# A change to a kernel

A Trainium2 kernel in raw Bass. Each change is traced through the code before it is run; then its result is given, and at the end why.

## The inputs

From the reference program:

~~~python
D_MODEL = 1024
BATCH = 1
SEQ = 1024
DEPTH = 2
CHUNK = 64
HEAD_DIM = 64
N_HEADS = D_MODEL // HEAD_DIM
A_BLOCK = 128
A_GROUP_CH = 128
A_WIDTH = D_MODEL
A_GROUPS = A_WIDTH // A_GROUP_CH
B_HEADS = N_HEADS
IDX_HEADS = 8
IDX_DIM = 64
TOPK_MAX = 256
Q_BLOCK = 128
C_HEADS = N_HEADS
C_KV_HEADS = N_HEADS // 8
WINDOW = 128
WINDOW_CHUNKS = WINDOW // CHUNK
N_BUCKETS = 32
MAX_DISTANCE = 128
D_FF = 4 * D_MODEL
EPS = 1e-6
N_EVEN = (DEPTH + 1) // 2
N_ODD = DEPTH // 2
EVEN_IN_WIDTHS = (A_WIDTH, A_WIDTH, B_HEADS * HEAD_DIM, HEAD_DIM, HEAD_DIM,
                  IDX_HEADS * IDX_DIM, IDX_DIM, IDX_HEADS)
EVEN_OUT_WIDTH = A_WIDTH + B_HEADS * HEAD_DIM
ODD_IN_WIDTH = C_HEADS * HEAD_DIM + 2 * C_KV_HEADS * HEAD_DIM
kernel_name = "hybrid_streaming_gmlp_dsa_swa_block"
_drawn_inputs = setup_inputs
def setup_inputs(seed: int = 0) -> dict:
    key = jax.random.key(seed)
    ks = jax.random.split(key, 16)
    f32 = jnp.float32
    nrm = lambda k, shape, scale: jax.random.normal(k, shape, f32) * scale
    return {
        "x": nrm(ks[0], (BATCH, SEQ, D_MODEL), 1.0),
        "rel_bias": nrm(ks[1], (N_BUCKETS, N_HEADS), 0.5),
        "norm_g": 1.0 + nrm(ks[2], (DEPTH, 4, D_MODEL), 0.05),
        "ffn_w1": nrm(ks[3], (DEPTH, D_MODEL, D_FF), D_MODEL ** -0.5),
        "ffn_w2": nrm(ks[4], (DEPTH, D_FF, D_MODEL), D_FF ** -0.5),
        "ab_w_in": nrm(ks[5], (N_EVEN, D_MODEL, sum(EVEN_IN_WIDTHS)), D_MODEL ** -0.5),
        "ab_w_out": nrm(ks[6], (N_EVEN, EVEN_OUT_WIDTH, D_MODEL), EVEN_OUT_WIDTH ** -0.5),
        "a_w_s": nrm(ks[7], (N_EVEN, A_GROUPS, A_BLOCK, A_BLOCK), A_BLOCK ** -0.5),
        "a_b_s": 1.0 + nrm(ks[8], (N_EVEN, A_GROUPS, A_BLOCK), 0.01),
        "a_ln_g": 1.0 + nrm(ks[9], (N_EVEN, A_WIDTH), 0.05),
        "a_ln_b": nrm(ks[10], (N_EVEN, A_WIDTH), 0.02),
        "c_w_in": nrm(ks[11], (N_ODD, D_MODEL, ODD_IN_WIDTH), D_MODEL ** -0.5),
        "c_w_out": nrm(ks[12], (N_ODD, C_HEADS * HEAD_DIM, D_MODEL), (C_HEADS * HEAD_DIM) ** -0.5),
        "c_sinks": nrm(ks[13], (N_ODD, C_HEADS), 1.0),
    }
def setup_inputs(seed=0):
    import zlib
    import numpy as np
    out = dict(_drawn_inputs(seed))
    spreads = {}
    factors = {}
    for name, (base, spread) in spreads.items():
        noise = np.random.default_rng([zlib.crc32(name.encode()), seed]).standard_normal(out[name].shape)
        drawn = base * np.exp(spread * noise) if base else spread * noise
        out[name] = __import__('jax').numpy.asarray(drawn.astype(out[name].dtype))
    for name, factor in factors.items():
        out[name] = (out[name] * factor).astype(out[name].dtype)
    return out
~~~

## The kernel

This version passes the check below. Parts that the changes do not touch are left out, as marked.

~~~python
import math
import numpy as np
import concourse.bass as bass
from concourse import mybir
F32 = mybir.dt.float32
F32R = mybir.dt.float32r
ALU = mybir.AluOpType
ACT = mybir.ActivationFunctionType
P = 128
T = 1024
D = 1024
FF = 4 * D
# ... lines 13 to 17 left out
NB = T // P
KT = D // P
# ... lines 20 to 26 left out
BASE_KB = 16512
# ... lines 28 to 31 left out
N_P0 = 6
T_AV = N_P0
T_Q = T_AV + 8
# ... lines 35 to 45 stand in the diff
A_Q = A_SM + 6
A_U = A_Q + 16
A_N1 = A_U + 16
A_F0 = A_N1 + 16
A_N2 = A_F0 + 64
A_P1 = A_N2 + 16
A_SM1 = A_P1 + 20
A_N3 = A_SM1 + 2
A_F1 = A_N3 + 16
B_AV = 0
# ... lines 56 to 64 stand in the diff
KEYS0 = [b + 1 for b in range(NB)]
WIDTH1 = [P if b == 0 else P + CHUNK for b in range(NB)]
T_BASE1 = [2 * g - (g + NB - 1) // NB for g in range(HG * NB + 1)]
# ... lines 68 to 71 left out
CREDIT = 8
# ... lines 73 to 85 left out
FILL = [fill_steps(0), fill_steps(1)]
FILL_TAIL = [range(32, 32), range(47, 48)]
def mask_off(b):
# ... lines 89 to 103 stand in the diff
    gcol = const("gain_cols", [P, 4, KT])
    ones = const("ones", [P, P])
    ones_r = const("ones_r", [33, P], F32R)
# ... lines 107 to 132 left out
    wraw = at("w_raw", [P, 4, 1024], F32, 8 * K)
    whl = at("w_split", [P, 4, 2, 1024], F32R, 24 * K)
    XT0 = 56 * K
    D0 = 120 * K
    xt = at("xn_T", [P, 2, 2, KT, 512], F32R, XT0)
    xn = at("xn", [P, 2, KT, 512], F32, XT0 + 32 * K)
    hid = at("hidden", [P, 4, 2, T], F32R, D0)
    xin = at("x_in", [P, 4, D], F32, D0)
    acc = at("acc", [P, NB, D], F32, D0 + 32 * K)
    rl2 = at("relu_h", [P, 2, 512], F32, D0 + 64 * K)
# ... lines 143 to 148 stand in the diff
    rl = at("relu_scores", [P, 2, T], F32, D0 + 58 * K)
    vT = at("v_T", [HD, T], F32, D0 + 58 * K)
# ... lines 151 to 193 left out
    part = at("part_sum", [P, 2, 512], F32, D0 + 76 * K)
# ... lines 195 to 198 left out
    ps = nc.alloc_psum_tensor("ps", [P, 8, 512], F32)
    hd = nc.dram_tensor("h_scratch", (T, D), F32, kind="Internal").ap()
# ... lines 201 to 207 left out
    def S(name):
        return nc.alloc_semaphore(name)
    passed = {nc.vector.engine: S("passed_v"), nc.gpsimd.engine: S("passed_p"), nc.tensor.engine: S("passed_t")}
    w_raw = [S(f"w_raw{i}") for i in range(4)]
    w_hi, w_lo = S("w_hi"), S("w_lo")
    a_full, a_free = S("a_full"), S("a_free")
    b_full, b_free = S("b_full"), S("b_free")
# ... lines 215 to 257 left out
    fp_ld = [S("first_part_ld0"), S("first_part_ld1")]
    od_ld = [S(f"half_sum_ld{t}") for t in range(NB)]
# ... lines 260 to 265 stand in the diff
        return A_NORM[s] + 12 * th + kt
    def tile_done(n):
        for s, t0 in ((0, 0), (1, T_F0), (2, T_P1), (3, T_F1)):
            if t0 <= n < t0 + 4:
                return a_full, first_pos(s, n - t0, 1) + 1
        for k, t0 in ((0, T_F0), (1, T_P1), (2, T_F1)):
            if t0 - 4 <= n < t0:
                j = n - (t0 - 4)
                return (u_done, 3 * k + j + 1) if j < 3 else (b_full, B_DONE[k + 1])
        if n < T_AV:
            return a_full, A_P0 + 2 * (n + 1)
        if n < T_Q:
            return b_full, B_AV + 8 * ((n - T_AV) // 2 + 1)
        if n < T_U:
            return a_full, A_Q + 2 * (n - T_Q + 1)
        if n < T_O0:
            return a_full, A_U + 2 * (n - T_U + 1)
        if n < T_O0 + 8:
            return fo_full, 16 * ((n - T_O0) // 4 + 1)
# ... lines 285 to 298 stand in the diff
        if n0 >= T_END:
            return
        act.wait_ge(w_raw[n0 % 4], 16 * (n0 // 4 + 1) + 32 * i)
        if n0 >= 4:
            sem, count = tile_done(n0 - 4)
            act.wait_ge(sem, count + i * (steps[0] if sem is a_full else steps[1]))
        nc.scalar.activation(whl[:, n0 % 4, 0, :], wraw[:, n0 % 4, :], ACT.Copy).then_inc(w_hi, 1)
    def split_lo(pool, n0, i=0):
        if n0 >= T_END:
            return
        pool.wait_ge(w_hi, n0 + 1 + 8 * i)
        nc.gpsimd.tensor_tensor(whl[:, n0 % 4, 1, :], wraw[:, n0 % 4, :],
                                whl[:, n0 % 4, 0, :].bitcast(F32), ALU.subtract).then_inc(w_lo, 1)
    w1v = w1.rearrange("l (k p) c -> l p k c", p=P)
# ... lines 313 to 315 left out
    def load_tile(sp, n0, src, i=0):
        if n0 >= 4:
            sp.wait_ge(w_lo, n0 - 3 + 8 * i)
        dst = wraw[:, n0 % 4, :]
        if len(src.shape) == 3:
            dst = dst.rearrange("p (k m) -> p k m", k=KT)
        sp.dma_start(dst, src).then_inc(w_raw[n0 % 4], 16)
    def tile_src(n):
        if n < T_AV:
            c = [COL_K, COL_IQ, COL_IQ + 128, COL_IQ + 256, COL_IQ + 384, COL_IKW][n]
            return inv[:, :, c:c + P]
        if n < T_Q:
            return inv[:, :, COL_V + P * (n - T_AV):COL_V + P * (n - T_AV + 1)]
        if n < T_U:
            return inv[:, :, COL_Q + P * (n - T_Q):COL_Q + P * (n - T_Q + 1)]
        if n < T_O0:
            return inv[:, :, COL_U + P * (n - T_U):COL_U + P * (n - T_U + 1)]
        if n < T_F0:
            return w_out[P * (n - T_O0):P * (n - T_O0 + 1), :]
        if T_P1 <= n < T_O1:
            c = ([8, 9] + list(range(8)))[n - T_P1] * P
            return cinv[:, :, c:c + P]
# ... lines 338 to 345 stand in the diff
    def project_tile(pe, n0, na0, i=0, m0=0):
        pe.wait_ge(w_lo, n0 + 1 + 8 * i)
        for th in range(2):
# ... lines 349 to 355 stand in the diff
                ready(kt)
            hi = whl[:, s, 0, kt * P + m0:(kt + 1) * P]
            lo = whl[:, s, 1, kt * P + m0:(kt + 1) * P]
            xh = xt[:, th, 0, kt, :]
            xl = xt[:, th, 1, kt, :]
            mm(o, hi, xh, kt == 0, False)
            mm(o, hi, xl, False, False)
            last = mm(o, lo, xh, False, kt == KT - 1)
        last.then_inc(a_full, 1)
    def project_first(pe, s):
        for th in range(2):
            if th:
                transpose_xn(pe, s, 1, 0, KT)
            for j in range(4):
                if th == 0:
                    pe.wait_ge(w_lo, FIRST[s] + j + 1)
                f = first_pos(s, j, th)
                pe.wait_ge(a_free, f - 3)
                project_half(FIRST[s] + j, f, th,
                             ready=None if j else lambda kt: pe.wait_ge(a_free, trans_pos(s, th, kt) + 1))
    def down_chunk(pe, n0, nb0, units, i=0):
        pe.wait_ge(w_lo, n0 + 2 + 8 * i)
        for t in range(NB):
            for half in range(2):
                f = nb0 + 2 * t + half
                pe.wait_ge(b_free, f - 3 + 32 * i)
                o = ps[:, 4 + f % 4, :]
                for j in range(2):
                    sh = hid[:, units[j], 0, t * P:(t + 1) * P]
                    sl = hid[:, units[j], 1, t * P:(t + 1) * P]
                    wh = whl[:, (n0 + j) % 4, 0, half * 512:(half + 1) * 512]
                    wl = whl[:, (n0 + j) % 4, 1, half * 512:(half + 1) * 512]
                    mm(o, sh, wh, j == 0, False)
                    mm(o, sh, wl, False, False)
                    last = mm(o, sl, wh, False, j == 1)
                last.then_inc(b_full, 1)
    def down_unit(n0, f, t, half, j, start, stop):
        o = ps[:, 4 + f % 4, :]
        sh = hid[:, j, 0, t * P:(t + 1) * P]
        sl = hid[:, j, 1, t * P:(t + 1) * P]
# ... lines 396 to 400 left out
    def down_last(pe, n0, s, late_units):
        nb0 = B_DONE[s] - 16
        pe.wait_ge(w_lo, n0 + 2)
        for t in range(2):
            for half in range(2):
                f = nb0 + 2 * t + half
                pe.wait_ge(b_free, f - 3)
                for j in range(2):
                    down_unit(n0, f, t, half, j, j == 0, False)
        late_units(0)
        for j in range(2, 4):
            pe.wait_ge(w_lo, n0 + j + 1)
            for t in range(2):
                for half in range(2):
                    f = nb0 + 2 * t + half
                    last = down_unit(n0, f, t, half, j, False, j == 3)
                    if j == 3:
                        last.then_inc(b_full, 1)
        late_units(1)
        for t in range(2, NB - 1):
            for half in range(2):
                f = nb0 + 2 * t + half
                pe.wait_ge(b_free, f - 3)
                for j in range(4):
                    last = down_unit(n0, f, t, half, j, j == 0, j == 3)
                last.then_inc(b_full, 1)
        if s < 4:
            transpose_xn(pe, s, 0, 0, 4)
        f = nb0 + 2 * (NB - 1)
        pe.wait_ge(b_free, f - 2)
        for j in range(4):
            for half in range(2):
                last = down_unit(n0, f + half, NB - 1, half, j, j == 0, j == 3)
                if j == 3:
                    last.then_inc(b_full, 1)
                elif half:
                    last.then_inc(u_done, 1)
            if s < 4 and j == 1:
                transpose_xn(pe, s, 0, 4, KT)
    def transpose_xn(pe, s, th, k0, k1):
        pe.wait_ge(n_x, 8 * s + 4 * (th + 1))
        for kt in range(k0, k1):
            f = trans_pos(s, th, kt)
            if f >= 4:
                pe.wait_ge(a_free, f - 3)
# ... lines 446 to 448 left out
            last.then_inc(a_full, 1)
    def looped(eng, n, body, peel):
        if n - peel > 0:
            with eng.Fori(0, n - peel, 1) as i:
# ... lines 453 to 460 stand in the diff
            sp.dma_start(dst, x[t * P:(t + 1) * P, :]).then_inc(h_ld[t], 16)
        for t in range(4):
            load_x(t)
        load_tile(sp, 0, tile_src(0))
        load_tile(sp, 1, tile_src(1))
        load_x(4)
        load_x(5)
        load_tile(sp, 2, tile_src(2))
# ... lines 469 to 477 left out
        sp.dma_start(gb[:], bcast(row, 1024)).then_inc(gb_ld, 16)
    def sp_norm(sp, s):
# ... lines 480 to 486 stand in the diff
        for t in range(4):
            load_h(t)
        for t in range(NB):
# ... lines 490 to 492 left out
            dst = out if s == 4 else hd
            sp.dma_start(dst[t * P:(t + 1) * P, :], acc[:, t, :]).then_inc(h_st, 16)
    def bcast(row, n):
        return bass.AP(row.tensor, row.offset, [[0, P], [1, n]])
    def sp_attn(sp, layer):
# ... lines 498 to 504 left out
        def od_tile(k):
            t, half = divmod(k % 16, 2)
            return od[t * P:(t + 1) * P, half * 512:(half + 1) * 512]
        def after_fill(k):
# ... lines 509 to 514 left out
            sp.dma_start(od_tile(k), part[:, k % 2, :]).then_inc(fo_sp[k % 2], 16)
# ... lines 516 to 518 left out
        def spill(i, b):
# ... lines 520 to 523 left out
            first = (2 * i if layer else 2 * i + 8) * 2
# ... lines 525 to 531 left out
        for i in range(HG):
            for b in range(NB):
# ... lines 534 to 550 left out
                if not layer and (i, b) == (2, 1):
                    for n in range(T_O0 + 8, T_O0 + 12):
                        load_tile(sp, n, tile_src(n))
# ... lines 554 to 556 left out
                    for t in range(4):
                        sp.dma_start(half_sum[:, t, :], od[t * P:(t + 1) * P, :]).then_inc(od_ld[t], 16)
    def toeplitz(l, h, n):
# ... lines 560 to 574 stand in the diff
                sp.dma_start(hid[:, 2 * (c % 2) + k, :, cols].bitcast(F32), catd[2 * c + k, :, :, cols]).then_inc(sem, 16)
    def load_units(sp, c):
        sp.dma_start(hid[:, 2 * (c % 2):2 * (c % 2) + 2].bitcast(F32).rearrange("p k l t -> p k (l t)"),
                     catd[2 * c:2 * c + 2].rearrange("k p l t -> p k (l t)")).then_inc(cat_ld[c % 2], 16)
    def sp_out(sp, L):
        first = L["first"]
        if first == 2:
            sp.wait_ge(fo_free, 48)
        for c in range(first, L["chunks"]):
            if c >= first + 2:
                sp.wait_ge(b_full, L["bo"] + 16 * (c - first - 1))
# ... lines 586 to 589 left out
            if c == first and first == 4:
                for t in range(4, NB):
                    sp.dma_start(acc[:, t, :], od[t * P:(t + 1) * P, :]).then_inc(od_ld[t], 16)
# ... lines 593 to 596 left out
    def sp_program(sp):
        def load_gain(g):
            sl = gb[:, 256 * (g % 4):256 * (g % 4) + 256]
            sp.dma_start(sl[:, 0:P], bcast(ln_g[g * P:(g + 1) * P], P)).then_inc(lg_ld[g % 4], 16)
            sp.dma_start(sl[:, P:2 * P], bcast(ln_b[g * P:(g + 1) * P], P)).then_inc(lg_ld[g % 4], 16)
        sp_start(sp)
        sp.wait_ge(a_free, trans_pos(0, 1, KT - 1) + 1)
# ... lines 604 to 606 left out
        sp.wait_ge(a_free, A_Q)
# ... lines 608 to 623 left out
        for g in range(GROUPS):
# ... lines 625 to 628 left out
            if g == GROUPS - 1:
                sp.wait_ge(a_full, A_U + 16)
# ... lines 631 to 664 left out
        m, th = divmod(f, 2)
# ... lines 666 to 673 left out
    def pool_program(pool):
# ... lines 675 to 693 left out
        def gains(g):
            vg = gv[:, :, g * P:(g + 1) * P]
            sl = gb[:, 256 * (g % 4):256 * (g % 4) + 256]
# ... lines 697 to 736 left out
        for n in range(T_P1, T_O1):
# ... lines 738 to 748 left out
            if n == T_P1 + 6:
                pool.wait_ge(at_ld, 32)
                for hg in range(HG):
                    rows = bias1[:, 4 * hg:4 * hg + 4, :]
# ... lines 753 to 758 left out
    def pool_attn0(pool):
# ... lines 760 to 762 left out
        def mask_bias(g):
# ... lines 764 to 770 left out
            nc.gpsimd.tensor_tensor(mb[:, g % 2, :, 0:wn], bias[:, 4 * (g // NB):4 * (g // NB) + 4, 2 * P - wn:2 * P],
                                    m.unsqueeze(1).to_broadcast([P, 4, wn]), ALU.add).then_inc(mb_ok, 1)
# ... lines 773 to 778 left out
        for g in range(HG * NB):
# ... lines 780 to 787 left out
            nc.gpsimd.tensor_tensor(osb[0:HD, s, :], osb[0:HD, s, :], ohl[:, s, 0, :].bitcast(F32), ALU.subtract).then_inc(o_rest, 1)
            pool.wait_ge(o_rest, g + 1)
            nc.gpsimd.tensor_tensor(ohl[:, s, 1, :], osb[0:HD, s, :], olo[:, s, :], ALU.add).then_inc(ol_ok, 1)
            pool.wait_ge(ol_ok, g + 1)
            if i % 2 and b >= NB - 2:
# ... lines 793 to 795 left out
                pool.wait_ge(w_lo, n + 2)
    def pool_attn1(pool):
        pool.wait_ge(w_lo, T_O1 + 4)
        for g in range(HG * NB):
# ... lines 800 to 808 left out
            nc.gpsimd.tensor_tensor(osb1[0:HD, s, :], osb1[0:HD, s, :], ohl1[:, s, 0, :].bitcast(F32), ALU.subtract).then_inc(s1_rest, 1)
            pool.wait_ge(s1_rest, g + 1)
            nc.gpsimd.tensor_tensor(ohl1[:, s, 1, :], osb1[0:HD, s, :], olo1[:, s, :], ALU.add).then_inc(s1_ok, 1)
    def pool_norm(pool, s):
        for j in range(LOOK):
            split_lo(pool, FIRST[s] + j)
    def pool_out(pool, L):
# ... lines 816 to 826 stand in the diff
            chain[0] += 1
            ins.then_inc(a_ch, 1)
# ... lines 829 to 834 left out
        def square_a(t, s):
            act.wait_ge(b_free, B_DONE[s] - 16 + 2 * t + 2)
# ... lines 837 to 850 left out
        def xn_high(s, th, k0, k1):
            for kt in range(k0, k1):
                f = trans_pos(s, th, kt)
                act.wait_ge(a_full, f + 1)
# ... lines 855 to 1070 left out
    def act_attn0(act):
# ... lines 1072 to 1088 left out
        for g in range(HG * NB):
# ... lines 1090 to 1105 left out
            nc.scalar.activation(rec[:, g % 2, :], ps[:, 4 + (X0[g] + g + KEYS0[b]) % 2, :], ACT.Copy).then_inc(d_free, 1)
# ... lines 1107 to 1116 left out
    def act_attn1(act):
# ... lines 1118 to 1130 left out
        for g in range(HG * NB):
            s = g % 2
            q = T_BASE1[g]
            if g % NB:
                act.wait_ge(t1_full, q + 1)
                act.wait_ge(o1_full, g - 1)
                nc.scalar.activation(pS1[0:HD, s, :], ps[0:HD, 4 + q % 2, :], ACT.Copy).then_inc(t1_hi, 1)
# ... lines 1138 to 1141 left out
            nc.scalar.activation(pL1[:, s, 0, :], ps[:, 4 + q % 2, :], ACT.Copy).then_inc(t1_hi, 1)
# ... lines 1143 to 1148 left out
            nc.scalar.activation(rec1[:, s, :], ps[:, 3, :], ACT.Copy).then_inc(d1_free, 1)
            if g + 5 < HG * NB:
                load_q(act, qst1, g + 5, g + 5)
    def act_out(act, L):
        for n in range(L["tf"] - 4, L["tf"]):
            split_hi(act, n)
    def act_ffn(act, L):
        sn = L["stage"]
        def relu_square(f, k, j, th, i=0):
            s = k % 2
            act.wait_ge(a_full, f + 1 + 8 * i)
            act.wait_ge(f_lo, CREDIT + k - 1 + 8 * i)
            nc.scalar.activation(rl2[:, s, :], ps[:, f % 4, :], ACT.Relu).then_inc(a_free, 1)
# ... lines 1162 to 1178 stand in the diff
        for kt in range(KT):
            f = trans_pos(sn, 1, kt)
            act.wait_ge(a_full, f + 1)
            nc.scalar.activation(xt[:, 1, 0, kt, :], ps[:, f % 4, :], ACT.Identity,
                                 scale=gcol[:, sn, kt:kt + 1]).then_inc(a_hi, 1)
        for j in range(4):
# ... lines 1185 to 1195 stand in the diff
            chain[0] += 1
            ins.then_inc(v_ch, 1)
            dve.wait_ge(v_ch, chain[0])
        def rstd(rs, sd, ss):
            link(nc.vector.reciprocal(rs[:], sd[:]))
            link(nc.vector.tensor_scalar(nw1[:], ss[:], 1.0 / D, EPS, ALU.mult, ALU.add))
            link(nc.vector.tensor_tensor(nw2[:], rs[:], rs[:], ALU.mult))
            link(nc.vector.tensor_tensor(nw2[:], nw2[:], nw1[:], ALU.mult))
# ... lines 1204 to 1215 left out
        def scale_x(s, t, src):
            nc.vector.tensor_scalar(xn[:, t // 4, :, (t % 4) * P:(t % 4 + 1) * P], src.rearrange("p (k m) -> p k m", k=KT),
                                    rsb[:, t:t + 1], None, ALU.mult).then_inc(n_x, 1)
        def last_chunk_and_norm(s):
# ... lines 1220 to 1228 left out
            def y(t):
                nc.vector.scalar_tensor_tensor(acc[:, t, :], acc[:, t, :], rsa[:, t:t + 1], gb[:],
                                               ALU.mult, ALU.mult).then_inc(n_y, 1)
# ... lines 1232 to 1235 left out
            def h(t):
                dve.wait_ge(h_ld[t], 16 * (s + 1))
                dve.wait_ge(n_y, 8 * (s - 1) + t + 1)
                nc.vector.tensor_tensor(acc[:, t, :], acc[:, t, :], hres[:, t % 4, :], ALU.add).then_inc(n_h, 1)
# ... lines 1240 to 1372 left out
        def topk(pair):
            rows = [masks[:, mask_off(b):mask_off(b) + (b + 1) * P] for b in pair]
# ... lines 1375 to 1517 left out
    def dve_attn1(dve):
# ... lines 1519 to 1537 left out
        def take_fill(k):
            dve.wait_ge(fo_full, k + 1)
            t, half = divmod(k % 16, 2)
            nc.vector.tensor_copy(acc[:, t, half * 512:(half + 1) * 512], ps[:, 7, :]).then_inc(fo_free, 1)
# ... lines 1542 to 1544 left out
        for g in range(HG * NB):
# ... lines 1546 to 1564 left out
            nc.vector.tensor_tensor(osb1[:, s, :], ps[:, 6, :], rec1[:, s, :], ALU.mult).then_inc(o1_ok, 1)
# ... lines 1566 to 1577 left out
                acc_tile(dve, L["bo"] + 16 * c, t, 0, other=half_sum if c == 0 and t < 4 else None)
    def acc_tile(dve, nb0, t, i, first=False, other=None):
        for half in range(2):
            f = nb0 + 2 * t + half
            a = acc[:, t, half * 512:(half + 1) * 512]
            dve.wait_ge(b_full, f + 1 + 32 * i)
            if first:
                nc.vector.tensor_copy(a, ps[:, 4 + f % 4, :]).then_inc(b_free, 1)
                continue
            if other is not None:
                nc.vector.tensor_tensor(a, ps[:, 4 + f % 4, :], other[:, t, half * 512:(half + 1) * 512], ALU.add).then_inc(b_free, 1)
                continue
            dve.wait_ge(b_free, f - 15 + 32 * i)
            nc.vector.tensor_tensor(a, a, ps[:, 4 + f % 4, :], ALU.add).then_inc(b_free, 1)
    def dve_ffn(dve, L, xn_low):
        sn = L["stage"]
        def square_low(f, k, j, th, i=0):
            s = k % 2
            dve.wait_ge(a_free, f + 1 + 8 * i)
            dve.wait_ge(f_lo, CREDIT + k - 1 + 8 * i)
            nc.vector.tensor_tensor(sq2[:, s, :], rl2[:, s, :], rl2[:, s, :], ALU.mult).then_inc(f_sq, 1)
            dve.wait_ge(f_sq, k + 1 + 8 * i)
            dve.wait_ge(f_hi, k + 1 + 8 * i)
# ... lines 1601 to 1613 stand in the diff
        for j in range(4):
            square_low(first_pos(sn, j, 1), L["f0"] + 4 + j, j, 1)
        dve.wait_ge(h_st, 128 * sn)
# ... lines 1617 to 1625 stand in the diff
        transpose_xn(pe, 0, 0, 0, KT)
        project_first(pe, 0)
        for n in range(4, T_AV):
            project_tile(pe, n, A_P0 + 2 * n, m0=IKW0 if n == 5 else 0)
        pe.wait_ge(a_free, A_P0 + 12)
# ... lines 1631 to 1634 left out
        last.then_inc(a_full, 1)
# ... lines 1636 to 1638 left out
        last.then_inc(a_full, 1)
        for k in range(2):
# ... lines 1641 to 1644 left out
            last.then_inc(a_full, 1)
        pe.wait_ge(oh_ld, 16)
        for k in range(2):
            f += 1
            pe.wait_ge(a_free, f - 3)
            nc.tensor.matmul(ps[0:HEADS, f % 4, 0:REL_SPAN], relb[:], oh[:, k, :], start=True, stop=True).then_inc(a_full, 1)
        pe.wait_ge(a_free, A_Q)
# ... lines 1652 to 1658 left out
        for cp in range(4):
            n = T_AV + 2 * cp
            pe.wait_ge(w_lo, n + 2)
            s = n % 4
            for t in range(NB):
                f = B_AV + 8 * cp + t
                if f >= 4:
                    pe.wait_ge(b_free, f - 3)
# ... lines 1667 to 1675 left out
                last.then_inc(b_full, 1)
        for m in range(8):
            project_tile(pe, T_Q + m, A_Q + 2 * m)
        for g in range(GROUPS):
# ... lines 1680 to 1684 left out
            for h in range(2):
                f = B_SV + 2 * g + h
                pe.wait_ge(b_free, f - 3)
# ... lines 1688 to 1714 left out
    def qk(stat, kk, w, d, first=0):
# ... lines 1716 to 1721 left out
    def fill(pe, units, n0, k, j0, j1):
        u = k // 2
        half = k % 2
# ... lines 1725 to 1729 left out
        for j in range(j0, j1):
            sh = units[:, u % 2, j, 0, :]
            sl = units[:, u % 2, j, 1, :]
# ... lines 1733 to 1812 left out
    def pe_attn1(pe):
        def logits(g, j):
            b, n, w = g % NB, 4 * g + j, WIDTH1[g % NB]
            first = (b + 1) * P - w
# ... lines 1817 to 1824 left out
        def transposes(g, keys, q):
            if q >= 2:
                pe.wait_ge(t1_free, q - 1)
            rows = keys.stop - keys.start
# ... lines 1829 to 1844 left out
        for g in range(HG * NB):
# ... lines 1846 to 1871 left out
            mm(o, value_pair(v2b[:, kv], b), pL1[:, s, 1, :], False, True).then_inc(o1_full, 1)
        for k in FILL_TAIL[1]:
            fill(pe, fu1, T_O1, k, 0, 4)
    def pe_out(pe, L):
        first = L["first"]
        def units(c):
            pe.wait_ge(cat_ld[c % 2], 16 * ((c - first) // 2 + 1) + (32 if first == 2 else 0))
# ... lines 1879 to 1882 left out
        pe.wait_ge(fo_free, 32 if first == 4 else 48)
        for c in range(first, L["chunks"] - 2):
            units(c)
            down_chunk(pe, L["to"] + 2 * c, L["bo"] + 16 * (c - first), (2 * (c % 2), 2 * (c % 2) + 1))
        units(L["chunks"] - 2)
# ... lines 1888 to 1911 stand in the diff
            sp_program(sp)
        @block.gpsimd
        def _(pool):
            pool_program(pool)
        @block.scalar
        def _(act):
            act_program(act)
        @block.vector
# ... lines 1920 to 1967 left out
~~~

## The check

Each version is built for the chip and then run in the instruction-level simulator with its race detector on. The run must end, and the outputs must be finite and agree with the reference within bounds. A version can fail by a data race, a semaphore race, a deadlock, NaN or inf, wrong values, a read of memory that it has not written, or a refusal by the build. The simulator fills memory that was never written with NaN and refuses most reads of bytes that still belong to an earlier tile.

## Change 1, to the kernel above

~~~diff
--- before.py
+++ after.py
@@ -35,11 +35,15 @@
 T_U = T_Q + 8
 T_O0 = T_U + 8
 T_F0 = T_O0 + 16
-T_P1 = T_F0 + 64
+T_P1 = T_F0 + 14
 T_O1 = T_P1 + 10
 T_F1 = T_O1 + 8
-T_END = T_F1 + 64
+T_END = T_F1 + 14
 LOOK = 3
+STEPS = 6
+PRODUCTS = 7
+RING = 3
+PAIRS = 10
 A_N0 = 0
 A_P0 = A_N0 + 16
 A_SM = A_P0 + 12
@@ -56,9 +60,9 @@
 B_SV = B_AV + 32
 B_O0 = B_SV + 16
 B_F0 = B_O0 + 48
-B_O1 = B_F0 + 240
+B_O1 = B_F0 + 32 + 28 * STEPS + 16
 B_F1 = B_O1 + 16
-B_END = B_F1 + 240
+B_END = B_F1 + 32 + 28 * STEPS + 16
 A_NORM = [A_N0, A_N1, A_N2, A_N3]
 B_DONE = [0, B_F0, B_O1, B_F1, B_END]
 SCORES = [(b + e, h) for b in range(2, NB, 2) for h in range(IDX_HEADS) for e in range(2)]
@@ -89,15 +93,16 @@
     return P * (b * (b + 1) // 2)
 def program(nc, x, rel_bias, norm_g, gain_cols, w1, w2, w_in, w_out, w_s, b_s, ln_g, ln_b,
             c_in, c_out, sinks, ident_c, onehot_c, out):
+    K = 1024
+    CONSTS = 8 * K - 160
     def at(name, shape, dt, off):
-        return nc.alloc_sbuf_tensor_at(name, shape, dt, offset=BASE_KB + off)
-    K = 1024
+        return nc.alloc_sbuf_tensor_at(name, shape, dt, offset=BASE_KB + (off if off < CONSTS else off - 160))
     used = [0]
     def const(name, shape, dt=F32):
         size = int(np.prod(shape[1:])) * 4
         o = used[0]
         used[0] += (size + 31) // 32 * 32
-        assert used[0] <= 8 * K, used[0]
+        assert used[0] <= CONSTS, used[0]
         return at(name, shape, dt, o)
     gb = const("gain_rows", [P, 1024])
     ident = const("ident", [P, P])
@@ -143,6 +148,10 @@
     sq2 = at("sq_h", [P, 2, 512], F32, D0 + 68 * K)
     hres = at("h_in", [P, 4, D], F32, D0 + 64 * K)
     junk = at("junk", [P, 1024], F32, D0 + 80 * K)
+    hraw = at("hid_blocks", [P, 4, 2, 512], F32, D0 + 16 * K)
+    hcomb = [at(f"hid_comb{k}", [P, 2, 2, 512], F32R, D0 + o * K) for k, o in enumerate((0, 8, 64))]
+    w2x = at("w2_raw_rest", [P, 2, 1024], F32, D0 + 72 * K)
+    wcomb = [at(f"w2_comb{k}", [P, 2, 2, 512], F32R, o) for k, o in enumerate((24 * K, 32 * K, D0 + 80 * K))]
     masks = at("masks", [P, mask_off(NB)], F32, D0)
     iq2 = at("iq_split", [P, IDX_HEADS, T], F32R, D0 + 18 * K)
     ik2 = at("ik_split", [P, 2, T], F32R, D0 + 50 * K)
@@ -260,6 +269,13 @@
     cat_ld = [S("cat_ld0"), S("cat_ld1")]
     cat_first, cat_rest = S("cat_last_first"), S("cat_last_rest")
     f_sq, f_hi, f_lo = S("f_sq"), S("f_hi"), S("f_lo")
+    w1_ld = [S("w1_ld0"), S("w1_ld1")]
+    w1_hi, w1_lo = S("w1_hi"), S("w1_lo")
+    w2_ld = [S("w2_ld_first"), S("w2_ld_rest")]
+    w2_sum, wc_hi, wc_lo = S("w2_sums"), S("w2_comb_hi"), S("w2_comb_lo")
+    h_sq = S("hid_squares")
+    hc_sum, hc_hi, hc_lo = S("hid_sums"), S("hid_comb_hi"), S("hid_comb_lo")
+    e_ok = S("quarters_changed")
     def first_pos(s, j, th):
         return A_NORM[s] + 8 + 12 * th + j
     def trans_pos(s, th, kt):
@@ -285,14 +301,16 @@
         if n < T_F0:
             return b_full, B_O0 + 16 * ((n - T_O0 - 8) // 2 + 1)
         if n < T_P1:
-            i, j = divmod(n - T_F0, 8)
-            return (a_full, A_F0 + 8 * i + 2 * (j + 1)) if j < 4 else (b_full, B_F0 + 32 * i + 16 * ((j - 4) // 2 + 1))
+            return ffn_done(n - T_F0, A_F0, B_F0)
         if n < T_O1:
             return a_full, A_P1 + 2 * (n - T_P1 + 1)
         if n < T_F1:
             return fo_full, 48
-        i, j = divmod(n - T_F1, 8)
-        return (a_full, A_F1 + 8 * i + 2 * (j + 1)) if j < 4 else (b_full, B_F1 + 32 * i + 16 * ((j - 4) // 2 + 1))
+        return ffn_done(n - T_F1, A_F1, B_F1)
+    def ffn_done(k, af, bf):
+        if k < 8:
+            return b_full, bf + 16 * ((k - 4) // 2 + 1)
+        return a_full, af + 56 + 2 * (k - 5)
     def own_wait(eng):
         eng.sem_inc(passed[eng.engine], 1)
     def split_hi(act, n0, i=0, steps=(8, 32)):
@@ -338,8 +356,13 @@
         if T_O1 <= n < T_F1:
             return c_out[P * (n - T_O1):P * (n - T_O1 + 1), :]
         lay, j = (0, n - T_F0) if n < T_P1 else (1, n - T_F1)
-        assert j < 4
-        return w1v[lay, :, :, j * P:(j + 1) * P]
+        if j < 4:
+            return w1v[lay, :, :, j * P:(j + 1) * P]
+        if j < 8:
+            return w2[lay, (j - 4) * P:(j - 3) * P, :]
+        if j < 10:
+            return w1v[lay, :, :, (22 + j) * P:(23 + j) * P]
+        return w2[lay, (18 + j) * P:(19 + j) * P, :]
     FIRST = [0, T_F0, T_P1, T_F1]
     def mm(out_ap, stat, mov, start, stop):
         return nc.tensor.matmul(out_ap, stat, mov, start=start, stop=stop)
@@ -349,7 +372,8 @@
             pe.wait_ge(a_free, na0 + th - 3 + 8 * i)
             project_half(n0, na0 + th, th, m0)
     def project_half(n0, f, th, m0=0, ready=None):
-        s = n0 % 4
+        project_slot(n0 % 4, f, th, m0, ready)
+    def project_slot(s, f, th, m0=0, ready=None):
         o = ps[0:P - m0, f % 4, :]
         for kt in range(KT):
             if ready and kt > 4:
@@ -453,8 +477,46 @@
                 body(i)
         for i in range(n - peel, n):
             body(i)
-    LAYERS = [dict(tf=T_F0, af=A_F0, bf=B_F0, to=T_O0, bo=B_O0, first=4, chunks=8, stage=1, f0=0),
-              dict(tf=T_F1, af=A_F1, bf=B_F1, to=T_O1, bo=B_O1, first=2, chunks=4, stage=3, f0=64)]
+    def w1_raw_tile(m):
+        return wraw[:, 2 + m % 2, :]
+    def w1_split_tile(m, l):
+        return whl[:, 2 + m % 2, l, :]
+    def w1_high(act, L, m, i=0, ready=None):
+        act.wait_ge(w1_ld[m % 2], 16 * (13 * L["lay"] + m // 2 + 1) + 32 * i)
+        if ready:
+            ready()
+        else:
+            act.wait_ge(a_full, L["af"] + 8 + 2 * (m - 1) + 8 * i)
+        nc.scalar.activation(w1_split_tile(m, 0), w1_raw_tile(m), ACT.Copy).then_inc(w1_hi, 1)
+    def w1_low(pool, L, m, i=0):
+        pool.wait_ge(w1_hi, 26 * L["lay"] + m + 1 + 4 * i)
+        nc.gpsimd.tensor_tensor(w1_split_tile(m, 1), w1_raw_tile(m), w1_split_tile(m, 0).bitcast(F32),
+                                ALU.subtract).then_inc(w1_lo, 1)
+    B11, B12 = wraw[:, 0:2, 0:512], wraw[:, 0:2, 512:1024]
+    B21, B22 = w2x[:, :, 0:512], w2x[:, :, 512:1024]
+    W_OPERAND = [B11, B21, B12, B22, B22, B21, B12]
+    A11, A12, A21, A22 = range(4)
+    H_OPERAND = [A11, A12, A21, A12, A11, A22, A21]
+    QUARTERS = [[(1, 1), (0, 0)], [(0, 0)], [(1, 1), (0, 1)], [(0, 1)], [(1, 1), (1, 0)], [(1, 0)], [(1, 1)]]
+    H_SPLITS = [(0, 0), (0, 1), (2, 0), (2, 1), (1, 0), (1, 1), (3, None), (4, None), (5, None), (6, None)]
+    H_READY = [2, 6, 6, 7, 8, 9, 10]
+    def pair(p):
+        return slice(0, 2) if p is None else slice(p, p + 1)
+    def hid_operand(r, p):
+        return hraw[:, H_OPERAND[r], pair(p), :]
+    def hid_split(r, p, l):
+        return hcomb[r % RING][:, pair(p), l, :]
+    def group(L, r, q=0):
+        return L["bf"] + 32 + 4 * r + q
+    def product_bank(r, q):
+        return ps[:, 4 * (1 - r % 2) + q, :]
+    def ring_free(eng, L, r, i):
+        if r >= RING:
+            eng.wait_ge(b_full, group(L, r - RING + 1) + 28 * i)
+        else:
+            eng.wait_ge(b_full, group(L, 0) + 28 * i)
+    LAYERS = [dict(tf=T_F0, af=A_F0, bf=B_F0, to=T_O0, bo=B_O0, first=4, chunks=8, stage=1, f0=0, tn=T_P1, lay=0),
+              dict(tf=T_F1, af=A_F1, bf=B_F1, to=T_O1, bo=B_O1, first=2, chunks=4, stage=3, f0=16, tn=T_END, lay=1)]
     def sp_start(sp):
         def load_x(t):
             dst = acc[:, t, :] if t < 4 else xin[:, t - 4, :]
@@ -480,7 +542,7 @@
         if s > 1:
             sp.wait_ge(h_st, 128 * (s - 1))
         if s % 2 == 0:
-            sp.wait_ge(f_lo, CREDIT + 32 * s)
+            sp.wait_ge(f_lo, CREDIT + 8 * s)
         src = x if s == 1 else hd
         def load_h(t):
             sp.dma_start(hres[:, t % 4, :], src[t * P:(t + 1) * P, :]).then_inc(h_ld[t], 16)
@@ -560,15 +622,40 @@
         return bass.AP(lined.tensor, (l * HEADS + h) * P * REL_SPAN + P - 1,
                        [[REL_SPAN - 1, P], [P * REL_SPAN, n], [1, 2 * P]])
     def sp_ffn(sp, lay, L):
+        base1, base2 = 26 * lay, 7 * STEPS * lay
+        def load_w1(m, j, i=0):
+            if j >= 2:
+                sp.wait_ge(w1_lo, base1 + j - 1 + 4 * i)
+            sp.dma_start(w1_raw_tile(j).rearrange("p (k m) -> p k m", k=KT), w1v[lay, :, :, m]).then_inc(w1_ld[j % 2], 16)
+        def load_w2(rows):
+            for p in range(2):
+                sp.dma_start(wraw[:, p, :], w2[lay][rows(p), :]).then_inc(w2_ld[0], 16)
+            for p in range(2):
+                sp.dma_start(w2x[:, p, :], w2[lay][rows(2 + p), :]).then_inc(w2_ld[1], 16)
         def body(i):
-            for j in range(8):
-                if j < 4:
-                    load_tile(sp, L["tf"] + 4 + j, w2[lay][bass.ds(i * 512 + j * P, P), :], i)
-                elif not isinstance(i, int):
-                    load_tile(sp, L["tf"] + 4 + j, w1v[lay, :, :, bass.ds(i * 512 + 512 + (j - 4) * P, P)], i)
-                elif L["tf"] == T_F0:
-                    load_tile(sp, T_P1 + j - 4, tile_src(T_P1 + j - 4))
-        looped(sp, 8, body, 1)
+            for j in range(2, 6):
+                load_w1(bass.ds(i * 512 + 512 + j * P, P), j, i)
+            if isinstance(i, int):
+                return
+            sp.wait_ge(wc_lo, base2 + 7 + 7 * i)
+            load_w2(lambda k: bass.ds(i * 512 + 1024 + k * P, P))
+        for n in range(L["tf"] + 4, L["tf"] + 8):
+            load_tile(sp, n, tile_src(n))
+        for j in range(2):
+            sp.wait_ge(w_lo, L["tf"] + 5 + j)
+            load_w1(slice(512 + j * P, 512 + (j + 1) * P), j)
+        sp.wait_ge(w_lo, L["tf"] + 8)
+        load_w2(lambda k: slice(512 + k * P, 512 + (k + 1) * P))
+        looped(sp, STEPS, body, 1)
+        for n in range(L["tf"] + 8, L["tf"] + 10):
+            sp.wait_ge(w1_lo, base1 + n - L["tf"] + 17)
+            load_tile(sp, n, tile_src(n))
+        sp.wait_ge(wc_lo, base2 + 7 * STEPS)
+        for n in range(L["tf"] + 10, L["tf"] + 14):
+            load_tile(sp, n, tile_src(n))
+        if lay == 0:
+            for n in range(T_P1, T_P1 + 4):
+                load_tile(sp, n, tile_src(n))
     def load_last_units(sp, c):
         for sem, cols in ((cat_first, slice(0, 2 * P)), (cat_rest, slice(2 * P, T))):
             for k in range(2):
@@ -816,11 +903,39 @@
         for n in range(L["tf"] - 4, L["tf"]):
             split_lo(pool, n)
     def pool_ffn(pool, L):
-        with pool.Fori(0, 7, 1) as i:
-            for j in range(8):
-                split_lo(pool, L["tf"] + j + LOOK, i)
-        for j in range(8 - LOOK):
-            split_lo(pool, L["tf"] + 56 + j + LOOK)
+        splits, sums, loads = 7 * STEPS * L["lay"], 4 * STEPS * L["lay"], 32 * STEPS * L["lay"]
+        def comb_low(r, i):
+            pool.wait_ge(wc_hi, splits + r + 1 + 7 * i)
+            nc.gpsimd.tensor_tensor(wcomb[r % RING][:, :, 1, :], W_OPERAND[r], wcomb[r % RING][:, :, 0, :].bitcast(F32),
+                                    ALU.subtract).then_inc(wc_lo, 1)
+        def comb_sum(k, i, dst, x, y, op):
+            if k:
+                pool.wait_ge(w2_sum, sums + k + 4 * i)
+            nc.gpsimd.tensor_tensor(dst, x, y, op).then_inc(w2_sum, 1)
+        def body(i):
+            comb_low(0, i)
+            pool.wait_ge(w2_ld[1], loads + 32 + 32 * i)
+            comb_sum(0, i, B12, B22, B12, ALU.subtract)
+            comb_low(1, i)
+            w1_low(pool, L, 2, i)
+            comb_low(2, i)
+            comb_sum(1, i, B12, B12, B11, ALU.add)
+            w1_low(pool, L, 3, i)
+            comb_sum(2, i, B21, B12, B21, ALU.subtract)
+            w1_low(pool, L, 4, i)
+            w1_low(pool, L, 5, i)
+            comb_low(3, i)
+            comb_sum(3, i, B22, B22, B12, ALU.subtract)
+            for r in range(4, PRODUCTS):
+                comb_low(r, i)
+        for n in range(L["tf"] + LOOK, L["tf"] + 8):
+            split_lo(pool, n)
+        for m in range(2):
+            w1_low(pool, L, m)
+        with pool.Fori(0, STEPS, 1) as i:
+            body(i)
+        for n in range(L["tf"] + 8, L["tf"] + 14):
+            split_lo(pool, n)
     def act_program(act):
         chain = [0]
         def link(ins):
@@ -1162,17 +1277,53 @@
             act.wait_ge(a_free, f + 1 + 8 * i)
         def square_hid(k, j, th):
             nc.scalar.activation(hid[:, j, 0, th * 512:(th + 1) * 512], rl2[:, k % 2, :], ACT.Square).then_inc(f_hi, 1)
-        def body(i, last_step=False):
-            for j in range(8):
-                if not last_step or j < 8 - LOOK:
-                    split_hi(act, L["tf"] + 8 + j + LOOK, i)
-                if j < 4:
-                    for th in range(2):
-                        f = L["af"] + 8 + 2 * j + th
-                        k = L["f0"] + 8 + 2 * j + th
-                        relu_square(f, k, j, th, i)
-                        act.wait_ge(b_full, L["bf"] + 16 * (j // 2 + 1) + 32 * i)
-                        square_hid(k, j, th)
+        splits, sums, loads = 7 * STEPS * L["lay"], 4 * STEPS * L["lay"], 32 * STEPS * L["lay"]
+        hsums = 6 * STEPS * L["lay"]
+        def comb_high(r, i):
+            if r < 2:
+                act.wait_ge(w2_ld[r], loads + 32 + 32 * i)
+            elif r in (2, 4, 5, 6):
+                act.wait_ge(w2_sum, sums + {2: 1, 4: 4, 5: 3, 6: 2}[r] + 4 * i)
+            ring_free(act, L, r, i)
+            nc.scalar.activation(wcomb[r % RING][:, :, 0, :], W_OPERAND[r], ACT.Copy).then_inc(wc_hi, 1)
+        def hid_high(r, p, i):
+            if r < 2:
+                act.wait_ge(h_sq, 8 * STEPS * L["lay"] + 4 * r + 2 * p + 1 + 8 * i)
+            elif r == 2:
+                act.wait_ge(hc_sum, hsums + p + 1 + 6 * i)
+            elif r in (3, 4):
+                act.wait_ge(hc_sum, hsums + r + 2 + 6 * i)
+            ring_free(act, L, r, i)
+            nc.scalar.activation(hid_split(r, p, 0), hid_operand(r, p), ACT.Copy).then_inc(hc_hi, 1)
+        def relu(j, th, i):
+            f = L["af"] + 8 + 2 * j + th
+            act.wait_ge(a_full, f + 1 + 8 * i)
+            nc.scalar.activation(hraw[:, 2 * th + j // 2, j % 2, :], ps[:, f % 4, :], ACT.Relu).then_inc(a_free, 1)
+        def body(i):
+            comb_high(0, i)
+            relu(0, 0, i)
+            hid_high(0, 0, i)
+            comb_high(1, i)
+            relu(0, 1, i)
+            w1_high(act, L, 2, i)
+            comb_high(2, i)
+            relu(1, 0, i)
+            hid_high(0, 1, i)
+            hid_high(2, 0, i)
+            relu(1, 1, i)
+            w1_high(act, L, 3, i)
+            relu(2, 0, i)
+            hid_high(2, 1, i)
+            hid_high(1, 0, i)
+            relu(2, 1, i)
+            w1_high(act, L, 4, i)
+            relu(3, 0, i)
+            hid_high(1, 1, i)
+            relu(3, 1, i)
+            w1_high(act, L, 5, i)
+            for r in range(3, PRODUCTS):
+                hid_high(r, None, i)
+                comb_high(r, i)
         for j in range(4):
             relu_square(first_pos(sn, j, 0), L["f0"] + j, j, 0)
             square_hid(L["f0"] + j, j, 0)
@@ -1185,11 +1336,23 @@
             relu_square(first_pos(sn, j, 1), L["f0"] + 4 + j, j, 1)
             square_hid(L["f0"] + 4 + j, j, 1)
             split_hi(act, L["tf"] + 4 + j)
-        for j in range(8, 8 + LOOK):
-            split_hi(act, L["tf"] + j)
-        with act.Fori(0, 6, 1) as i:
+        for m in range(2):
+            w1_high(act, L, m, ready=lambda: act.wait_ge(b_full, L["bf"] + 16))
+        with act.Fori(0, STEPS, 1) as i:
             body(i)
-        body(6, True)
+        for j in range(4):
+            for th in range(2):
+                f = L["af"] + 56 + 2 * j + th
+                k = L["f0"] + 8 + 2 * j + th
+                if j == 0:
+                    act.wait_ge(b_full, L["bf"] + 32 + 28 * STEPS)
+                relu_square(f, k, j, th)
+                square_hid(k, j, th)
+            if j < 2:
+                act.wait_ge(a_full, L["af"] + 56 + 2 * (j + 1))
+            split_hi(act, L["tf"] + 8 + j)
+        for n in range(L["tf"] + 12, L["tf"] + 14):
+            split_hi(act, n)
     def dve_program(dve):
         chain = [0]
         def link(ins):
@@ -1601,13 +1764,63 @@
             cs = slice(th * 512, (th + 1) * 512)
             nc.vector.tensor_tensor(hid[:, j, 1, cs], sq2[:, s, :], hid[:, j, 0, cs].bitcast(F32),
                                     ALU.subtract).then_inc(f_lo, 1)
-        def body(i, chunks=2):
-            for j in range(4):
-                for th in range(2):
-                    square_low(L["af"] + 8 + 2 * j + th, L["f0"] + 8 + 2 * j + th, j, th, i)
-            for c in range(chunks):
-                for t in range(NB):
-                    acc_tile(dve, L["bf"] + 32 + 16 * c, t, i)
+        hsplits, hsums = PAIRS * STEPS * L["lay"], 6 * STEPS * L["lay"]
+        def block(j, th, i):
+            dve.wait_ge(a_free, L["af"] + 8 + 2 * j + th + 1 + 8 * i)
+            o = hraw[:, 2 * th + j // 2, j % 2, :]
+            nc.vector.tensor_tensor(o, o, o, ALU.mult).then_inc(h_sq, 1)
+        def block_ok(j, th, i):
+            dve.wait_ge(h_sq, 8 * STEPS * L["lay"] + 2 * j + th + 1 + 8 * i)
+        def hid_low(r, p, i):
+            dve.wait_ge(hc_hi, hsplits + H_SPLITS.index((r, p)) + 1 + PAIRS * i)
+            nc.vector.tensor_tensor(hid_split(r, p, 1), hid_operand(r, p), hid_split(r, p, 0).bitcast(F32),
+                                    ALU.subtract).then_inc(hc_lo, 1)
+        def hid_sum(dst, x, y, op, p=None):
+            nc.vector.tensor_tensor(hraw[:, dst, pair(p), :], hraw[:, x, pair(p), :], hraw[:, y, pair(p), :], op).then_inc(hc_sum, 1)
+        def take(r, q, i):
+            f = group(L, r, q)
+            dve.wait_ge(b_full, f + 1 + 28 * i)
+            dve.wait_ge(b_free, f - 3 + 28 * i)
+            for th, half in QUARTERS[r]:
+                e = acc[:, 4 * th + q, half * 512:(half + 1) * 512]
+                last = nc.vector.tensor_tensor(e, e, product_bank(r, q), ALU.add)
+            last.then_inc(b_free, 1)
+        def change_quarters(k):
+            c22 = acc[:, 4:8, 512:1024]
+            nc.vector.tensor_tensor(acc[:, 4:8, 0:512], c22, acc[:, 4:8, 0:512], ALU.subtract).then_inc(e_ok, 1)
+            nc.vector.tensor_tensor(acc[:, 0:4, 512:1024], c22, acc[:, 0:4, 512:1024], ALU.subtract).then_inc(e_ok, 1)
+            dve.wait_ge(e_ok, 4 * L["lay"] + 2 * k + 2)
+        def body(i):
+            block(0, 0, i)
+            block(0, 1, i)
+            hid_low(0, 0, i)
+            block_ok(0, 1, i)
+            hid_sum(A21, A11, A21, ALU.subtract, 0)
+            block(1, 0, i)
+            block(1, 1, i)
+            hid_low(0, 1, i)
+            block_ok(1, 1, i)
+            hid_sum(A21, A11, A21, ALU.subtract, 1)
+            hid_low(2, 0, i)
+            block(2, 0, i)
+            hid_low(2, 1, i)
+            block(2, 1, i)
+            hid_low(1, 0, i)
+            block_ok(2, 1, i)
+            hid_sum(A21, A22, A21, ALU.subtract, 0)
+            block(3, 0, i)
+            block(3, 1, i)
+            hid_low(1, 1, i)
+            block_ok(3, 1, i)
+            hid_sum(A21, A22, A21, ALU.subtract, 1)
+            dve.wait_ge(hc_sum, hsums + 4 + 6 * i)
+            hid_sum(A12, A21, A12, ALU.subtract)
+            hid_sum(A11, A21, A11, ALU.add)
+            for r in range(PRODUCTS):
+                for q in range(4):
+                    take(r, q, i)
+                    if q == 1 and 1 <= r <= 4:
+                        hid_low(r + 2, None, i)
         for j in range(4):
             square_low(first_pos(sn, j, 0), L["f0"] + j, j, 0)
         xn_low(sn, 1, 0, KT)
@@ -1617,9 +1830,15 @@
         for c in range(2):
             for t in range(NB):
                 acc_tile(dve, L["bf"] + 16 * c, t, 0, first=c == 0)
-        with dve.Fori(0, 6, 1) as i:
+        dve.wait_ge(b_free, L["bf"] + 32)
+        change_quarters(0)
+        with dve.Fori(0, STEPS, 1) as i:
             body(i)
-        body(6, 0)
+        dve.wait_ge(b_free, L["bf"] + 32 + 28 * STEPS)
+        change_quarters(1)
+        for j in range(4):
+            for th in range(2):
+                square_low(L["af"] + 56 + 2 * j + th, L["f0"] + 8 + 2 * j + th, j, th)
     def pe_program(pe):
         pe.sem_inc(f_lo, CREDIT)
         pe.wait_ge(c_ld, 16 * 4)
@@ -1888,24 +2107,50 @@
         down_last(pe, L["tf"] - 4, L["stage"],
                   lambda part: pe.wait_ge(cat_rest if part else cat_first, 32 if first == 4 else 64))
     def pe_ffn(pe, L):
-        def chunks(i):
-            for c in range(2):
-                pe.wait_ge(f_lo, CREDIT + L["f0"] + 8 + 4 * (c + 1) + 8 * i)
-                down_chunk(pe, L["tf"] + 12 + 2 * c, L["bf"] + 32 + 16 * c, (2 * c, 2 * c + 1), i)
-        def up(i):
-            for j in range(4):
-                project_tile(pe, L["tf"] + 8 + j, L["af"] + 8 + 2 * j, i)
+        hsplits, wsplits = PAIRS * STEPS * L["lay"], 7 * STEPS * L["lay"]
+        def up(j, i=0, m=None):
+            pe.wait_ge(w1_lo, 26 * L["lay"] + (j if m is None else m) + 1 + 4 * i)
+            for th in range(2):
+                f = L["af"] + 8 + 2 * (j if m is None else m) + th
+                if j < 2:
+                    pe.wait_ge(b_free, group(L, 0) - 4 + 28 * (i if m is None else STEPS))
+                pe.wait_ge(a_free, f - 3 + 8 * i)
+                project_slot(2 + j % 2, f, th)
+        def product(r, i):
+            hc, wc = hcomb[r % RING], wcomb[r % RING]
+            pe.wait_ge(hc_lo, hsplits + H_READY[r] + PAIRS * i)
+            pe.wait_ge(wc_lo, wsplits + r + 1 + 7 * i)
+            if r == 1:
+                pe.wait_ge(a_free, L["af"] + 16 + 8 * i)
+            for q in range(4):
+                if r == 0:
+                    pe.wait_ge(b_free, group(L, r, q) - 3 + 28 * i)
+                elif r > 1:
+                    pe.wait_ge(b_free, group(L, r, q) - 7 + 28 * i)
+                o = product_bank(r, q)
+                for p in range(2):
+                    sh = hc[:, p, 0, q * P:(q + 1) * P]
+                    sl = hc[:, p, 1, q * P:(q + 1) * P]
+                    mm(o, sh, wc[:, p, 0, :], p == 0, False)
+                    mm(o, sh, wc[:, p, 1, :], False, False)
+                    last = mm(o, sl, wc[:, p, 0, :], False, p == 1)
+                last.then_inc(b_full, 1)
         project_first(pe, L["stage"])
         for c in range(2):
             pe.wait_ge(f_lo, CREDIT + L["f0"] + 6 + 2 * c)
             down_chunk(pe, L["tf"] + 4 + 2 * c, L["bf"] + 16 * c, (2 * c, 2 * c + 1))
-        with pe.Fori(0, 6, 1) as i:
-            up(i)
-            chunks(i)
-        up(6)
-        pe.wait_ge(f_lo, CREDIT + L["f0"] + 60)
-        down_last(pe, L["tf"] + 60, L["stage"] + 1,
-                  lambda part: pe.wait_ge(f_lo, CREDIT + L["f0"] + 64))
+        with pe.Fori(0, STEPS, 1) as i:
+            for j in range(4):
+                up(j, i)
+            for r in range(PRODUCTS):
+                product(r, i)
+        for j in range(2):
+            up(j, m=4 * STEPS + j)
+        for j in range(2, 4):
+            project_tile(pe, L["tf"] + 6 + j, L["af"] + 56 + 2 * j)
+        pe.wait_ge(f_lo, CREDIT + L["f0"] + 12)
+        down_last(pe, L["tn"] - 4, L["stage"] + 1,
+                  lambda part: pe.wait_ge(f_lo, CREDIT + L["f0"] + 16))
     with nc.Block() as block:
         @block.sync
         def _(sp):
~~~

### Trace

1. Hunks in order.
 - Constants: 14 tiles per FFN instead of 64; `STEPS = 6`, `PRODUCTS = 7`, `RING = 3`, `PAIRS = 10`; B positions grow by 32+28*6+16.
 - `at`/`CONSTS`: every tensor above the constants moves down 160 bytes.
 - New aliases: `hraw`, `hcomb`, `w2x`, `wcomb`. New semaphores: `w1_*`, `w2_*`, `wc_*`, `h_sq`, `hc_*`, `e_ok`.
 - `tile_done`/`ffn_done` and `tile_src` are renumbered; `project_slot` is split out.
 - Helpers for w1, operands, banks and ring; `LAYERS` gets `tn`, `lay` and `f0=16`; `sp_norm` waits `CREDIT + 8 * s`.
 - SP, Pool, ACT, DVE and PE FFN programs are rewritten.

2. Space. `wcomb[2]` ends at D0+88K = 208K: 16512 + 212992 − 160 = 229344 bytes, against 224 KiB = 229376. It fits. Constants must be at most 8032 bytes; several constant lines are left out, so that sum cannot be formed.

3. Is the algebra right? `hraw` index `2*th + j//2` gives A11, A12, A21, A22.
 - Pool makes B12 = B22−B12 (T3), then B12 = T3+B11 (T2), B21 = T2−B21 (T4), B22 = B22−T2 (T1).
 - DVE makes A21 = A11−A21 (S3), then A22−S3 (S2), A12 = S2−A12 (−S4), A11 = S2+A11 (S1).
 - Products 0..6 are P1, P2, P7, −P3, P5, P4, P6 of Winograd's form.
 - `change_quarters` stores C22−C21 and C22−C12. These need P5+P4 and P7−P3; C22 needs P1+P7+P5+P6; C11 needs P1+P2. `QUARTERS` lists exactly those, and the same involution at the end restores C21 and C12.

4. Coverage. w1 tile m = 4i+j has hidden block 4+m, up to m=25 → block 29. `(22 + j)` with j=8,9 gives 30, 31. w2 first rows, then 512..3583 in six steps, then `18 + j` gives 28..31. Every block appears once.

5. Slots: T_F0=46, T_P1=60, T_O1=70, T_F1=78. tf%4=2, so tf+4..7 occupy slots 2,3,0,1.
 - w1 tiles 0,1 overwrite the raw slots after `w_lo` tf+5, tf+6, and the split slots after b_full bf+16, which ends the chunk using tf+4 and tf+5.
 - `wcomb[0..1]` are whl slots 0,1; `ring_free` waits bf+32, the end of the chunk with tf+6, tf+7.
 - At the tail, tf+8 returns to slot 2: `tile_done(tf+4)` alone would not cover w1 tile 24, but ACT waits a_full af+58, then af+60 for j=1. SP waits w1_lo base1+25 and +26.
 - tf+10, tf+11 need all products read: ACT waited b_full bf+32+168. tf+12 waits `ffn_done(8)` = af+62, where PE finishes tf+8.
 Slot residues of T_P1, T_O1 and T_F1 changed (2,0,0 to 0,2,2); the printed users take `% 4`. Some fill lines are left out.

6. Do aliases clash in SBUF? `hcomb[0..1]` and `hraw` lie over `hid`. ACT's first `comb_high(0)` waits b_full bf+32 before any relu or split, so the hid reads are over. `hcomb[2]` covers `rl2`/`sq2`, whose readers precede that chunk. `w2x` covers half of `hres`; its load waits w_lo tf+8, which follows a split waiting for projection tf+3 of the second token half, hence all `n_x` and all `h(t)`. On the way out, rl2 and hid are written after all products. hres for stage 2 waits f_lo 8+16, the count two layers-of-16 now give (s=2 → 16, s=4 → 32).

7. PSUM. Odd products use banks 0–3, shared with the up projections. Product 1 waits a_free af+16+8i: all eight up halves evacuated. The next `up` waits b_free bf+28+28(i+1) = bf+56 for i=0: products 0..5 taken. The tail uses 28*STEPS likewise. Even products: r=0 waits group−3, meaning the same bank four groups earlier; r>1 waits group−7, eight groups earlier. For `down_last`, B_F0=96 gives nb0=296, 296%4=0, so bank 4+f%4 matches product 6's q. No engine pair meets in a bank.

8. Middle-step semaphores. `h_sq` order is (0,0),(0,1),(1,0),…; `hid_high(0,1)` waits 3, r=1 waits 5 and 7: blocks (2,0) and (3,0). ACT's split order 00,01,20,21,10,11,3..6 equals `H_SPLITS`. H_READY 2,6,6,7..10 agrees with DVE's `hc_lo` order. `hc_sum` targets 1,2 for S3, 5 for −S4, 6 for S1; r=5,6 follow the wait for 5. `w2_sum` targets 1,4,3,2 match T3,T1,T4,T2. w2 loads: initial plus five bodies = six steps, 32 per semaphore per step. w1_ld: 13 per parity per layer.

9. In-place overwrites. Does `comb_sum(1)` destroy T3 before ACT reads it? It follows `comb_low(2)`, which waits wc_hi of `comb_high(2)`. `comb_sum(3)` follows `comb_low(3)`, which needs ACT's copy of the old B22. DVE's change of A21 follows `hid_low(2, p)`; the overwrite of A12 follows `hid_low(1,1)`; RAW on S2 is held by hc_sum 4.

10. Deadlock. ACT `comb_high(2)` needs Pool sum 0, which needs only w2_ld and wc_hi 1. `hid_high(2,1)` follows relu(2,0); DVE reaches `hid_low(2,1)` before block(2,1), and ACT does relu(2,1) after `hid_high(1,0)`, satisfied by block(2,0). `hid_high(3)` needs product 0; DVE interleaves splits 3..6 at q=1 of r=1..4, and product 4 needs hc_lo 8, given during r=2. Pool's w1_low(5) precedes comb_low(3), while ACT's w1_high(5) precedes its r=3 copy. SP waits wc_lo 7+7i after the w1 loads. No cycle appears.

11. `take` puts an increment only on the second add. Is the first add covered? The Trainium skill's PSUM page states that the VectorE queue is strict FIFO; the next use of that (1,1) region is two products later, behind `b_free` f−3, with several DVE adds between. For (1,1) of r=6 into r=0 of the next step, group f−4 is waited for.

12. Operands: `take` has one PSUM input; Pool touches SBUF only; F32R outputs are written as F32R by engines. `change_quarters` writes exactly over its own input; its reads wait b_free bf+32 (bf+32+28*STEPS at the end), and its results wait e_ok 4*lay+2k+2.

13. Weighing. Nothing found fails. The riskiest new access is the odd product in banks 0–3, closed by `pe.wait_ge(a_free, L["af"] + 16 + 8 * i)` and the `b_free` wait in `up`. Remaining doubt lies in unseen lines: the constant area, and slot use in the second layer's attention. The forecast is a pass.

Verdict before the run: it passes the check (chance of passing: 75 in 100).

### Result

The version passed the check.

## Why change 1 passed

A near version was refused by the build:

~~~text
AssertionError: scalar_tensor_tensor: in0 and in1 cannot both be in PSUM; an instruction reads at most one non-scalar input from PSUM (copy one to SBUF first)
  line 1550, in dve_program: dve_ffn(dve, LAYERS[0], xn_low)
  line 1822, in dve_ffn: body(i)
  line 1780, in body: block(0, 0, i)
  line 1758, in block: nc.vector.scalar_tensor_tensor(hraw[:, 2 * th + j // 2, j % 2, :], o, 0.0, o, ALU.max, ALU.mult).then_inc(a_free, 1)
~~~

From that version to this one (the hunks that bear on the fault; 4 others are left out):

~~~diff
--- before.py
+++ after.py
@@ -274,4 +274,5 @@
     w2_ld = [S("w2_ld_first"), S("w2_ld_rest")]
     w2_sum, wc_hi, wc_lo = S("w2_sums"), S("w2_comb_hi"), S("w2_comb_lo")
+    h_sq = S("hid_squares")
     hc_sum, hc_hi, hc_lo = S("hid_sums"), S("hid_comb_hi"), S("hid_comb_lo")
     e_ok = S("quarters_changed")
@@ -1287,24 +1289,36 @@
         def hid_high(r, p, i):
             if r < 2:
-                act.wait_ge(a_free, L["af"] + 8 + 4 * r + 2 * p + 1 + 8 * i)
+                act.wait_ge(h_sq, 8 * STEPS * L["lay"] + 4 * r + 2 * p + 1 + 8 * i)
             elif r == 2:
                 act.wait_ge(hc_sum, hsums + p + 1 + 6 * i)
             elif r in (3, 4):
-                act.wait_ge(hc_sum, hsums + 9 - r + 6 * i)
+                act.wait_ge(hc_sum, hsums + r + 2 + 6 * i)
             ring_free(act, L, r, i)
             nc.scalar.activation(hid_split(r, p, 0), hid_operand(r, p), ACT.Copy).then_inc(hc_hi, 1)
+        def relu(j, th, i):
+            f = L["af"] + 8 + 2 * j + th
+            act.wait_ge(a_full, f + 1 + 8 * i)
+            nc.scalar.activation(hraw[:, 2 * th + j // 2, j % 2, :], ps[:, f % 4, :], ACT.Relu).then_inc(a_free, 1)
         def body(i):
             comb_high(0, i)
+            relu(0, 0, i)
             hid_high(0, 0, i)
             comb_high(1, i)
+            relu(0, 1, i)
             w1_high(act, L, 2, i)
+            comb_high(2, i)
+            relu(1, 0, i)
             hid_high(0, 1, i)
-            comb_high(2, i)
             hid_high(2, 0, i)
+            relu(1, 1, i)
             w1_high(act, L, 3, i)
+            relu(2, 0, i)
             hid_high(2, 1, i)
             hid_high(1, 0, i)
+            relu(2, 1, i)
             w1_high(act, L, 4, i)
+            relu(3, 0, i)
             hid_high(1, 1, i)
+            relu(3, 1, i)
             w1_high(act, L, 5, i)
             for r in range(3, PRODUCTS):
@@ -1753,10 +1767,9 @@
         hsplits, hsums = PAIRS * STEPS * L["lay"], 6 * STEPS * L["lay"]
         def block(j, th, i):
-            f = L["af"] + 8 + 2 * j + th
-            dve.wait_ge(a_full, f + 1 + 8 * i)
-            o = ps[:, f % 4, :]
-            nc.vector.scalar_tensor_tensor(hraw[:, 2 * th + j // 2, j % 2, :], o, 0.0, o, ALU.max, ALU.mult).then_inc(a_free, 1)
+            dve.wait_ge(a_free, L["af"] + 8 + 2 * j + th + 1 + 8 * i)
+            o = hraw[:, 2 * th + j // 2, j % 2, :]
+            nc.vector.tensor_tensor(o, o, o, ALU.mult).then_inc(h_sq, 1)
         def block_ok(j, th, i):
-            dve.wait_ge(a_free, L["af"] + 8 + 2 * j + th + 1 + 8 * i)
+            dve.wait_ge(h_sq, 8 * STEPS * L["lay"] + 2 * j + th + 1 + 8 * i)
         def hid_low(r, p, i):
             dve.wait_ge(hc_hi, hsplits + H_SPLITS.index((r, p)) + 1 + PAIRS * i)
@@ -2099,4 +2113,6 @@
             for th in range(2):
                 f = L["af"] + 8 + 2 * (j if m is None else m) + th
+                if j < 2:
+                    pe.wait_ge(b_free, group(L, 0) - 4 + 28 * (i if m is None else STEPS))
                 pe.wait_ge(a_free, f - 3 + 8 * i)
                 project_slot(2 + j % 2, f, th)
@@ -2105,12 +2121,16 @@
             pe.wait_ge(hc_lo, hsplits + H_READY[r] + PAIRS * i)
             pe.wait_ge(wc_lo, wsplits + r + 1 + 7 * i)
+            if r == 1:
+                pe.wait_ge(a_free, L["af"] + 16 + 8 * i)
             for q in range(4):
-                f = group(L, r, q)
-                pe.wait_ge(b_free, f - 3 + 28 * i)
-                o = ps[:, 4 + f % 4, :]
+                if r == 0:
+                    pe.wait_ge(b_free, group(L, r, q) - 3 + 28 * i)
+                elif r > 1:
+                    pe.wait_ge(b_free, group(L, r, q) - 7 + 28 * i)
+                o = product_bank(r, q)
                 for p in range(2):
                     sh = hc[:, p, 0, q * P:(q + 1) * P]
                     sl = hc[:, p, 1, q * P:(q + 1) * P]
-                    mm(o, sh, wc[:, p, 0, :], p == 0 and not CHAINED[r], False)
+                    mm(o, sh, wc[:, p, 0, :], p == 0, False)
                     mm(o, sh, wc[:, p, 1, :], False, False)
                     last = mm(o, sl, wc[:, p, 0, :], False, p == 1)
~~~

The builder's message gives the rule: a VectorE instruction reads "at most one non-scalar input from PSUM". The Trainium skill's PSUM page agrees, adding that a second PSUM input is read as zeros.

The near version's `block` passed `o = ps[:, f % 4, :]` as both inputs of `scalar_tensor_tensor`, so the build stopped at `block(0, 0, i)`. Here ScalarE's `relu` moves the bank into `hraw` with `ACT.Relu` and raises `a_free`. `block` waits for that count, then squares with `tensor_tensor(o, o, o, ALU.mult)`, both inputs in SBUF. The square has its own count, `h_sq`, on which `hid_high(r < 2)` and `block_ok` now wait; `a_free` would show only the unsquared value.

The next step's `relu` cannot overwrite `hraw` early. ACT's `comb_high(0, i)` comes first, and its `ring_free` waits for `group(L, 0) + 28 * i`, after every product of the previous step and so after all ten hidden splits.

The other risk is odd products in banks 0 to 3, shared with the up projections. `pe.wait_ge(a_free, L["af"] + 16 + 8 * i)` and `up`'s wait for `group(L, 0) - 4 + 28 * i` close it. The near version never ran, so it does not test this part (not run).

On a chip. No chip run of this version is shown, and a pass in the simulator leaves that open.

The trace in hindsight. The forecast was right. Steps 7 to 10 decided it: bank sharing, semaphore counts, in-place sums and engine order, all of which recount correctly.

Step 1 is false in "B positions grow by 32+28*6+16": that sum is 216 and replaces 240, so each FFN span shrinks by 24.

Step 12 checked the single PSUM input only for `take`. It did not name `block`, where the near version broke; this version's `block` reads `hraw` alone.

Step 2 left the constant area open because lines are left out; the build passed `assert used[0] <= CONSTS`, which settles it. Step 5's left-out fill lines and the second layer's slots are settled for the simulator by the pass.

To carry over. When relu and square are moved onto VectorE straight from a matmul bank, count the PSUM tensor inputs of each instruction, the same tensor twice included. If the work is split over two engines, check that readers wait on the second one's count.
